# A change to a kernel

A Trainium2 kernel in raw Bass. Each change is traced through the code before it is run; then its result is given, and at the end why.

## The inputs

From the reference program:

~~~python
D_MODEL = 1024
BATCH = 1
SEQ = 1024
DEPTH = 1
D_MIX = 2 * D_MODEL
D_CONV = D_MIX // 2
D_LRU = D_MIX - D_CONV
CONV_GROUPS = 8
LRU_HEADS = 8
LRU_HEAD_DIM = D_LRU // LRU_HEADS
CONV_KERNEL = 31
SHORT_CONV = 4
LRU_C = 8.0
D_IN = 3 * D_CONV + 2 * D_LRU
EPS = 1e-6
GRID_W = 64
CTX_LEN = 256
N_MIXERS = 2
M_HEADS = 4
M_DV = D_MODEL // M_HEADS
M_DK = M_DV // 2
M_CHUNK = 128
M_PROJ = 2 * M_HEADS * M_DK + 2 * M_HEADS * M_DV + 4 * M_HEADS
F_GROUPS = 8
F_GROUP_DIM = D_MODEL // F_GROUPS
FFN_DIM = 2816
CONV_W = 3
_drawn_inputs = setup_inputs
def setup_inputs(seed=0):
    out = dict(first_inputs(seed))
    for name, value in second_inputs(seed + 1).items():
        if name != "x":
            out[name + "_2"] = value
    return out
def setup_inputs(seed=0):
    import zlib
    import numpy as np
    out = dict(_drawn_inputs(seed))
    spreads = {}
    factors = {'dw_b': 3.961,
     'cln_b': 6.651,
     'pw2_b': 3.675,
     'br': 8.0,
     'bi': 5.924,
     'ffn_conv_b_2': 7.823}
    for name, (base, spread) in spreads.items():
        noise = np.random.default_rng([zlib.crc32(name.encode()), seed]).standard_normal(out[name].shape)
        drawn = base * np.exp(spread * noise) if base else spread * noise
        out[name] = __import__('jax').numpy.asarray(drawn.astype(out[name].dtype))
    for name, factor in factors.items():
        out[name] = (out[name] * factor).astype(out[name].dtype)
    return out
~~~

## The kernel

This version passes the check below. Parts that the changes do not touch are left out, as marked.

~~~python
from contextlib import ExitStack
import concourse.bass as bass
from concourse import mybir
F32 = mybir.dt.float32
F32R = mybir.dt.float32r
ALU = mybir.AluOpType
ACT = mybir.ActivationFunctionType
ds = bass.ds
P = 128
EPS = 1e-6
BIG = 1e30
GRID = 64
def block_pair_kernel(nc, A, out):
    x, ctx = A["x"][0], A["ctx_2"][0]
    SEQ, D = x.shape
    CTX = ctx.shape[0]
    KD = D // P
    NT = SEQ // P
# ... lines 19 to 23 left out
    HEADS, DK, DV = 4, P, D // 4
    ALL = CTX + SEQ
    NCH = ALL // P
    HQ = HEADS * DK
    MP = A["m_in_w_2"].shape[2]
# ... lines 29 to 33 left out
    ada_w, m_in_w, m_out_w = A["ada_w_2"][0], A["m_in_w_2"][0], A["m_out_w_2"][0]
# ... lines 35 to 42 left out
    proj_d = dram("proj_d", [MP, ALL])
# ... lines 44 to 69 left out
    place("m_in_b", vec(A["m_in_b_2"][0][0:GATE_ROW]), GATE_ROW // P)
# ... lines 71 to 73 left out
    with ExitStack() as ctxs:
# ... lines 75 to 79 left out
        shared = {}
        def share(total, *events):
            at_count = 0
            for name, n in events:
                shared[name] = (total, at_count)
# ... lines 85 to 93 stand in the diff
            share(f"{a}_then_{b}", (a, n), (b, 0))
        share("pool_stage", ("msum_zero", 1), ("pads_zero", 1))
        def ev(name):
            name = shared.get(name, (name, 0))[0]
            if name not in sems:
                sems[name] = sem(name)
            return sems[name]
# ... lines 101 to 104 left out
        def at(name, n):
            return ev(name), n + (1 if name in BEGIN_AT_ONE else shared.get(name, (name, 0))[1])
        XH = sb("XH", [P, KD, SEQ], F32R)
        XL = sb("XL", [P, KD, SEQ], F32R)
        XCH = sb("XCH", [P, KD, CTX], F32R)
        XCL = sb("XCL", [P, KD, CTX], F32R)
# ... lines 111 to 113 left out
        B1 = sb("B1", [P, KD, SEQ])
        B2 = sb("B2", [P, KD, SEQ])
# ... lines 116 to 121 left out
        ident = sb("ident", [P, P])
# ... lines 123 to 127 left out
        SC = sb("SC", [P, 9, KD])
        eps = sb("eps", [P, 1])
        ones = sb("ones", [P, 1])
        small = sb("small", [P, 6, 16])
# ... lines 132 to 137 left out
        PS = [ctxs.enter_context(nc.psum_tensor(f"PS{b}", [P, SEQ], F32)) for b in range(4)]
        lxpad = SCR[:, VP:VP + LP]
        T = [SCR[:, 0:SEQ], SCR[:, VP:VP + SEQ]] + [SCR[:, VP + LP + SEQ * n:VP + LP + SEQ * (n + 1)] for n in range(5)]
        LS = T[0][:, 0:5 * 2 * HEADS * ALL // P].rearrange("p (q w) -> p q w", q=5)
        b2 = B2[:].rearrange("p k t -> p (k t)")
        b1 = B1[:].rearrange("p k t -> p (k t)")
        ls_t, sg_t, vc_t, th_t, cs_t = (b2[:, n * D:(n + 1) * D] for n in range(3, 8))
        ada_t = b2[:, 0:3 * D].rearrange("p (k n) -> p k n", k=KD)
# ... lines 146 to 151 left out
        late_acc = b1[:, 2 * ALL:2 * ALL + LATE * HALF]
        xsH = XCH[:].rearrange("p k t -> p (k t)")[:, 0:SEQ]
        xsL = XCL[:].rearrange("p k t -> p (k t)")[:, 0:SEQ]
        PIECE = 4 * P
        PIECES = 3 * D // PIECE
        mod_in = [B1[:, 4 * h:4 * h + 4, :].rearrange("p a (b n) -> p (a b) n", n=PIECE) for h in range(2)]
        MOD_PS = PS[2][:, SEQ // 2:SEQ // 2 + 3 * KD]
        LATE_PS = PS[2][:, SEQ // 2:SEQ // 2 + LATE * BLOCKS]
# ... lines 160 to 165 stand in the diff
        def act_tile(n):
            return B1[:, n, :] if n < KD else act_in_t[n % 4]
        def pcol(name, k=0):
            return PV[:, ds(k + col[name], 1)]
        def pvec(name, n):
            return PV[:, col[name]:col[name] + n]
        RF, RI, RB, RM, RZ, RO = (b2[0:36, ALL * n:ALL * (n + 1)] for n in range(6))
        UN = [b1[0:36, ALL * n:ALL * (n + 1)] for n in range(2, 6)] + [RB]
        stage = [b1[:, ALL * n:ALL * (n + 1)] for n in range(2)]
        RQ = [RI, RF, RO, RZ, RM]
        M = []
        for d, flat in enumerate((b1, b2)):
# ... lines 178 to 183 left out
            loaded = [("q", HQ, HEADS), ("k", HQ, HEADS), ("v", D, D // P), ("U", HQ, HEADS), ("M", HQ, HEADS)]
            n_loaded = sum(n for _, n, _ in loaded)
            m["slots"] = []
            for slot, (buf, off) in enumerate(((flat, 0), (SCR, d * n_loaded))):
# ... lines 188 to 204 left out
        hi_done, lo_done, unit_used = sem("hi_done"), sem("lo_done"), sem("unit_used")
        taken = [sem("psum_taken0"), sem("psum_taken1")]
        gates_in = ev("gate_weights_landed")
        class Product:
            unit, tile = 0, 0
            def __init__(self, n, units=None, tiles=None):
                self.U, self.T, self.n = Product.unit, Product.tile, n
                Product.unit += units or n
                Product.tile += tiles or n
                self.end = Product.unit + 2
        L1 = Product(KD, 6 * KD, 6 * KD)
# ... lines 216 to 226 left out
            return 2 * KD + 4 * i + 1
        def cs_unit(i):
            return 2 * KD + 4 * i + 2
        def gate_unit(i):
# ... lines 231 to 236 stand in the diff
        STORES = [(1 + Gx.n - n + 1) // 2 for n in range(2)]
        G5 = Product(KD)
        G6 = Product(2 * KF)
        down = [(k, min(KD, KF - k)) for k in range(0, KF, KD)]
        G7 = [Product(KD) for _ in down]
        LAST_UNIT = Product.unit
        def cols_of(w, k0, kc, c):
            return w[k0 * P:(k0 + kc) * P, :].rearrange("(k p) n -> p k n", p=P)[:, :, ds(c, P)]
# ... lines 245 to 257 left out
            def link(self, ins):
                self.sig(ins)
                self.wait()
        def bc(a, n):
            return a.rearrange("p (h o) -> p h o", o=1).to_broadcast([a.shape[0], a.shape[1], n])
        def recurrence(eng, prepare, heads, step=None, steps=0):
# ... lines 264 to 286 left out
        def _(sp):
            def unit(U, slot, src, kc=KD):
                sp.wait_ge(lo_done, U + 1)
                sp.dma_start(raw[slot][:, 0:kc, :], src).then_inc(landed[slot], 16)
            for name in BEGIN_AT_ONE:
                sp.sem_inc(ev(name), 1)
            sp.wait_ge(*at("stage_zero", 1))
# ... lines 294 to 296 left out
            sp.wait_ge(*at("rms", 1))
            for q in range(PIECES):
# ... lines 299 to 301 left out
                if q == 1:
                    sp.wait_ge(*at("xT_sb", NT))
                    sp.dma_start(xT_d.rearrange("(k p) t -> p k t", p=P), B2[:]).then_inc(ev("xT_out"), 16)
# ... lines 305 to 325 left out
            sp.dma_start(ctxT_d.rearrange("(k p) t -> p k t", p=P),
                         SCR[:, VP:VP + 2 * SEQ].rearrange("p (k t) -> p k t", k=KD)).then_inc(ev("ctxT_out"), 16)
# ... lines 328 to 369 left out
            with sp.Fori(0, KD // 2) as i:
                for s in range(2):
                    unit(G2.U + 2 * i + s, s, cols_of(pw2_w, 0, KD, 2 * P * i + s * P))
                    cs_load(2 * i + s, s, i)
            for s in range(2):
                unit(G3.U + s, s, cols_of(w_out, 0, KD, s * P))
# ... lines 376 to 382 left out
            with sp.Fori(0, KD // 2 - 1) as i:
                for s in range(2):
                    unit(G3.U + 2 + 2 * i + s, s, cols_of(w_out, 0, KD, 2 * P * i + (2 + s) * P))
                    sp.wait_ge(*at(f"res_free{s}", i + 1))
                    sp.dma_start(T[s], xT_d[ds(2 * P * i + (2 + s) * P, P), :]).then_inc(ev(f"res_in{s}"), 16)
            def proj_unit(t, s):
                unit(GxG.U + t, (GxG.U + s) % 2, cols_of(m_in_w, 0, KD, MP - P if isinstance(t, int) and t == 0 else t * P + -P))
            def proj_store(t, s, ctx=False):
                sp.wait_ge(*at("proj_sb", t + 1))
                c0 = 0 if ctx else CTX
# ... lines 393 to 399 stand in the diff
                sp.wait_ge(*at("x2_sb", k + 2))
                sp.dma_start(x2_d.rearrange("(k p) t -> p k t", p=P)[:, k:k + 2, :], B2[:, k:k + 2, :]).then_inc(ev("x2_out"), 16)
            W = ALL // 16
            sp.wait_ge(*at("proj_out0", 16))
            for d in range(2):
# ... lines 405 to 410 stand in the diff
            for t in range(4, 6):
                proj_unit(t, t % 2)
                proj_store(t - 2, t % 2)
            sp.wait_ge(*at("lf_sb", 1))
# ... lines 415 to 418 left out
            for t in range(6, Q_TILES + 3):
                proj_unit(t, t % 2)
                proj_store(t - 2, t % 2)
            def rows_store():
                sp.wait_ge(*at("rows_sb", 1))
                for q, (f, b) in enumerate(zip(RQ, UN)):
                    for d, r in enumerate((f[0:HEADS, :], b[32:32 + HEADS, :])):
# ... lines 426 to 430 left out
                if h >= 2:
                    sp.wait_ge(*at("late_summed", h - 1))
                c = HALF * (EARLY + h)
                sp.dma_start(late_t[h % 2], ada_w.rearrange("(k p) n -> p k n", p=P)[:, :, c:c + HALF]).then_inc(ev(f"late_in{h % 2}"), 16)
# ... lines 435 to 441 stand in the diff
                    late_load(h)
                    h += 1
            assert h == LATE
            for t in range(Gx.n - 1, Gx.n + 1):
                unit(GxG.U + t + 2, (GxG.U + t) % 2, cols_of(m_out_w, 0, KD, (t - Gx.n + 1) * P))
                proj_store(t, t % 2)
# ... lines 448 to 453 left out
            def chunk_load(n, d, slot, outputs=True):
                m = M[d]["slots"][slot]
                if not isinstance(n, int) or n >= 2:
                    sp.wait_ge(*at(f"chunk_free{d}", n + -1))
                c = chunk_of(n, d) * P
                r0 = 0 if outputs else HQ
                sp.dma_start(m["qkv" if outputs else "kv"],
                             proj_d[r0:2 * HQ + D, :].rearrange("(h p) t -> p h t", p=P)[:, :, ds(c, P)]).then_inc(ev(f"chunk_in{d}{slot}"), 16)
                r = NCOL + 2 * HEADS * d
                sp.dma_start(m["UM"], rows_d[r:r + 2 * HEADS, ds(c, P)].rearrange("(o h) t -> o h t", o=1)
                             .to_broadcast([P, 2 * HEADS, P])).then_inc(ev(f"chunk_in{d}{slot}"), 16)
# ... lines 465 to 536 left out
        def _(pool):
# ... lines 538 to 542 left out
            pool.sem_inc(lo_done, 2)
            nc.gpsimd.memset(ident[:], 0.0).then_inc(step.sem, 1)
            nc.gpsimd.memset(avg[:], 1.0 / D).then_inc(step.sem, 1)
            nc.gpsimd.memset(mask[0][:], 0.0).then_inc(step.sem, 1)
            nc.gpsimd.memset(mask[1][:], 0.0).then_inc(step.sem, 1)
            nc.gpsimd.memset(eps[:], EPS).then_inc(step.sem, 1)
# ... lines 549 to 597 left out
            def low_tiles(g, n=None):
                n = n or g.n
                if n >= 2:
                    with pool.Fori(0, n // 2) as i:
                        for s in range(2):
                            low(g.U + 1 + 2 * i + s, (g.U + 1 + s) % 2)
                if n % 2:
                    low(g.U + n, (g.U + n) % 2)
# ... lines 606 to 610 left out
            low_tiles(G1b)
            low_tiles(G2)
            pool.wait_ge(*at("xl_G2", KD))
            nc.gpsimd.memset(T[4], 0.0).then_inc(ev("ssq_ok"), 1)
            nc.gpsimd.memset(T[6], 0.0).then_inc(ev("ssq_ok"), 1)
            def x1_sums(i, n=2):
                for s in range(2):
# ... lines 618 to 620 left out
                    pool.wait_ge(*at("sq_ok", 2 * i + s + 1))
                    pool.wait_ge(*at("ssq_ok", 2 * (2 * i + s) + 2))
                    tt(T[4], T[4], T[3], ALU.add).then_inc(ev("ssq_ok"), 1)
                    tt(T[6], T[6], T[5], ALU.add).then_inc(ev("ssq_ok"), 1)
            x1_sums(0)
# ... lines 626 to 631 stand in the diff
                m = M[d]["slots"][slot]
                pool.wait_ge(*at("w_ok", 2 * j + (2 * NC + d + 1)))
                pool.wait_ge(*at("dc_ps", HEADS * 2 * j + HEADS * (2 * NC + d - 1)))
                tt(M[d]["q2"], m["q"], m["U"], ALU.mult).then_inc(ev("q2_ok"), 1)
            with pool.Fori(0, NT // 2) as i:
# ... lines 637 to 639 left out
            def read_low(c, s):
# ... lines 641 to 644 left out
                pool.sem_inc(ev(f"low_sb{s}"), 1)
            low(G5.U + 1, (G5.U + 1) % 2)
            with pool.Fori(0, NT // 2 - 1) as i:
# ... lines 648 to 687 left out
        def _(act):
            step = Chain(act, "act_step")
            f = nc.scalar.activation
            def high(U, slot, kc=KD):
                act.wait_ge(landed[slot], U // 2 * 16 + 16)
                act.wait_ge(unit_used, U + 1)
                f(wh[slot][:, 0:kc, :], raw[slot][:, 0:kc, :], ACT.Copy).then_inc(hi_done, 1)
            def high_at(base, i, kc=KD):
                act.wait_ge(landed[base % 2], 16 * i + 16 * (base // 2 + 1))
                act.wait_ge(unit_used, 2 * i + (base + 1))
                f(wh[base % 2][:, 0:kc, :], raw[base % 2][:, 0:kc, :], ACT.Copy).then_inc(hi_done, 1)
            def second(g, kc=KD):
                high_at(g.U + 1, 0, kc)
            def tiles(g, evac, opened=True, kc=KD, kc_next=KD):
                def pair(i, first, kcs):
                    for s in range(2):
# ... lines 704 to 707 left out
                        if evac:
                            act.wait_ge(unit_used, 2 * i + (g.U + s + 3))
# ... lines 710 to 717 left out
            act.dma_start(ctx_t, ctx.rearrange("(c p) d -> p c d", p=P)).then_inc(ev("ctx_tok"), 16)
# ... lines 719 to 725 left out
            f(small[:, 1, 0:NT + NC], small[:, 0, 0:NT + NC], ACT.Sqrt, scale=1.0 / D, bias=eps[:]).then_inc(ev("rms"), 1)
            act.wait_ge(*at("pv", 1))
# ... lines 728 to 730 left out
            f(lam4[:, 1, :], lam4[:, 0, :], ACT.Exp, scale=-1.0).then_inc(ev("lam_e"), 1)
            high(0, 0)
            second(L1)
            act.wait_ge(*at("mod_ok", 1))
            for k in range(KD):
                act.wait_ge(*at("h_t", k + 1))
                f(XH[:, k, :], T[5 + k % 2], ACT.Identity, bias=MOD[:, k:k + 1]).then_inc(ev("xh_L1"), 1)
            act.wait_ge(*at("pj", 1))
            act.wait_ge(*at("ctxT_out", 16))
            act.wait_ge(*at("xT_out", 16))
            def hi(U):
# ... lines 742 to 746 left out
                act.wait_ge(unit_used, U + 1)
                f(wh[U % 2][:, 0:kc, :], raw[U % 2][:, 0:kc, :], ACT.Copy).then_inc(hi_done, 1)
            def done(U):
                act.wait_ge(unit_used, U + 3)
            def pj(i, n):
                return PJ[:, i, TAPS + SHORT + n:TAPS + SHORT + n + 1]
            def lx_evac(i):
# ... lines 754 to 756 left out
                f(lxpad[:, SHORT - 1:SHORT - 1 + SEQ], PS[1][:], ACT.Copy).then_inc(ev("lx_sb"), 1)
                act.wait_ge(*at("lx_sb", i + 1))
                act.sem_inc(taken[1], 1)
            for j in range(KD):
# ... lines 761 to 764 left out
                f(sg_t, PS[0][:], ACT.Sigmoid).then_inc(taken[0], 1)
# ... lines 766 to 769 left out
                act.sem_inc(taken[1], 1)
            hi(lx_unit(0) + 2)
            lx_evac(0)
            for i in range(KD):
# ... lines 774 to 779 left out
                act.sem_inc(taken[0], 1)
# ... lines 781 to 788 left out
                act.sem_inc(taken[1], 1)
# ... lines 790 to 793 left out
                f(r_t, PS[2][:], ACT.Sigmoid, bias=pj(i, 2)).then_inc(ev("r_ok"), 1)
                f(i_t, PS[0][:], ACT.Sigmoid, bias=pj(i, 3)).then_inc(ev("i_ok"), 1)
                act.wait_ge(*at("i_ok", i + 1))
                act.sem_inc(taken[0], 1)
# ... lines 798 to 800 left out
                f(th_t, r_t, ACT.Tanh, scale=pj(i, 5)).then_inc(ev("th_raw"), 1)
                f(a_t, r_t, ACT.Exp, scale=pj(i, 4)).then_inc(ev("a_ok"), 1)
# ... lines 803 to 805 left out
                f(r_t, r_t, ACT.Copy, bias=1.0).then_inc(ev("th_ok"), 1)
                act.wait_ge(*at("m2", i + 1))
                f(th_t, th_t, ACT.Sqrt).then_inc(ev("mult_ok"), 1)
# ... lines 809 to 811 left out
            for k in range(KD):
                act.wait_ge(*at(f"lru_in{k % 2}", 16 * (k // 2 + 1)))
                if k == 0:
                    act.wait_ge(unit_used, L1.end)
# ... lines 816 to 821 left out
            for g, k0 in ((G1a, 0), (G1b, KD // 2)):
                tiles(g, lambda t, ps, tk: f(B2[:, ds(t + k0, 1), :].rearrange("p a t -> p (a t)"), ps[:], ACT.Copy).then_inc(tk, 1), g is G1a)
            second(G2)
            act.wait_ge(*at("var_ps", 1))
            f(small[:, 1, 0:NT], PS[3][:, 0:NT], ACT.Sqrt, bias=eps[:]).then_inc(ev("ln_sd"), 1)
            for k in range(KD):
# ... lines 828 to 832 left out
                step.link(f(T[2 + k % 2], B1[:, k, :], ACT.Silu, scale=pcol("cln_g", k), bias=pcol("cln_b", k)))
                if k == 0:
                    act.wait_ge(unit_used, G1b.end)
                f(XH[:, k, :], T[2 + k % 2], ACT.Copy).then_inc(ev("xh_G2"), 1)
            tiles(G2, None)
            def x_used(before, release, k, kc=KD):
                if k < kc - 1:
                    act.wait_ge(*at(release, k + 1))
                else:
                    act.wait_ge(unit_used, before.end)
# ... lines 843 to 846 left out
                x_used(G2, "x_used_G2", k)
                f(XH[:, k, :], B1[:, k, :], ACT.Copy).then_inc(ev("xh_G3"), 1)
            def x1_squares(i, s0=0, s1=2):
                for s in range(s0, s1):
# ... lines 851 to 856 stand in the diff
                    f(T[3], x1, ACT.Square)
                    f(T[5], x1, ACT.Square, scale=pcol("final_g", t)).then_inc(ev("sq_ok"), 1)
            x1_squares(0, 0, 1)
            act.wait_ge(*at("ctx_in", 16))
            act.wait_ge(*at("sc_ok", 1))
# ... lines 862 to 874 stand in the diff
            def proj(t, s, bias, ctx=False, fn=ACT.Identity, scale=None):
                b = (PAIR + s) % 2
                act.wait_ge(unit_used, t + (GxG.U + 3))
                act.wait_ge(*at(f"proj_out{s}", 8 * t + -8 * s))
                if ctx:
                    step.sig(f(stage[s][:, 0:CTX], PS[2 + s][:, 0:CTX], fn, bias=bias))
                step.sig(f(stage[s][:, CTX:ALL], PS[b][:], fn, bias=bias))
                step.wait()
                if scale is not None:
                    step.link(f(stage[s][:, CTX:ALL], stage[s][:, CTX:ALL], ACT.Copy, scale=scale))
                act.sem_inc(ev("proj_sb"), 1)
                act.sem_inc(taken[b], 1)
            def proj_pairs(first, n, ctx=False, fn=ACT.Identity):
                with act.Fori(0, n // 2) as i:
                    step.loop(i, 2 if fn == ACT.Identity and not ctx else 4)
# ... lines 890 to 896 stand in the diff
            for t in range(1, Q_TILES + 1):
                if t >= 2:
                    high_at(GxG.U + t + 1, 0)
                proj(t, t % 2, pcol("m_in_b", t - 1))
                if t == 3:
# ... lines 902 to 908 stand in the diff
            def weights(k, slot, d, seq):
                m = M[d]["slots"][slot]
                n, x, j, y = indices(k, slot, d)
                act.wait_ge(*at(f"chunk_in{d}{slot}", 32 * k + 32))
# ... lines 913 to 917 left out
                act.wait_ge(*at("rec_zero", 1))
                f(M[d]["va"][:, :, 0:DV], PS[1][:].rearrange("p (h e) -> p h e", h=HEADS), ACT.Copy).then_inc(ev("va_ok"), 1)
            def heads(k, slot, d, seq):
# ... lines 921 to 929 left out
                act.sem_inc(ev(f"h_sb{d}"), 1)
            recurrence(act, weights, heads)
            def read_ssq(c, s):
# ... lines 933 to 940 left out
                f(small[:, 4, HEADS * s:HEADS * (s + 1)], small[:, 3, HEADS * s:HEADS * (s + 1)], ACT.Sqrt, scale=1.0 / DV, bias=eps[:]).then_inc(ev("hrms"), 1)
            def gate_load(c, s):
                act.dma_start(T[s].rearrange("p (k t) -> p k t", k=KD),
                              proj_d[GATE_ROW - D:GATE_ROW, :].rearrange("(k p) t -> p k t", p=P)[:, :, ds(P * c + CTX, P)]).then_inc(ev(f"o_in{s}"), 16)
# ... lines 945 to 967 left out
            def y_tiles(i, opened=False):
                if opened:
                    high_at(G5.U + 2, i)
                for s in range(2):
# ... lines 972 to 975 left out
                    act.wait_ge(unit_used, 2 * i + (G5.U + s + 3))
# ... lines 977 to 981 left out
                    act.sem_inc(taken[b], 1)
# ... lines 983 to 986 left out
            act.wait_ge(*at("stat2_ps", 1))
            f(small[:, 1, 0:NT], PS[2][:, 0:NT], ACT.Sqrt, bias=eps[:]).then_inc(ev("n2_sd"), 1)
            for k in range(KD):
# ... lines 990 to 992 left out
                f(T[2 + k % 2], B2[:, k, :], ACT.Square).then_inc(ev("xsq_ok"), 1)
            act.wait_ge(*at("xsq_used", KD))
            act.wait_ge(*at("n2_done", 1))
            f(T[6], PS[3][:], ACT.Sqrt, bias=eps[:]).then_inc(ev("n3_sd"), 1)
            for k in range(KD):
                act.wait_ge(*at("h2_t", k + 1))
                if k == 0:
                    act.wait_ge(unit_used, G5.end)
                f(XH[:, k, :], T[2 + k % 2], ACT.Identity, bias=ADA[:, 3 * KD + k, 0:1]).then_inc(ev("xh_G6"), 1)
            def ffn_tile(j, opened=False):
                high_at(G6.U + 2 if opened else G6.U + 1, j)
                b = G6.T % 2
                act.wait_ge(unit_used, 2 * j + (G6.U + 3))
# ... lines 1006 to 1008 left out
                f(T[1], PS[b][:], ACT.Identity, scale=pcol("ffn_conv_w", j + KF), bias=pcol("ffn_conv_b_2", j)).then_inc(ev("g_sb"), 1)
                act.wait_ge(*at("g_sb", 2 * j + 2))
                act.sem_inc(taken[b], 1)
# ... lines 1012 to 1045 left out
            act.wait_ge(*at("stat4_ps", 1))
            f(small[:, 1, 0:NT], PS[2][:, 0:NT], ACT.Sqrt, bias=eps[:]).then_inc(ev("n4_sd"), 1)
# ... lines 1048 to 1053 left out
        def _(pe):
# ... lines 1055 to 1069 left out
            def tile(U, slot, ps, tk, nth, kc=KD, X=(XH, XL), n=SEQ, **kw):
                pe.wait_ge(lo_done, U + 3)
                pe.wait_ge(tk, nth + 1)
                product(ps, slot, kc, X, n, **kw).then_inc(unit_used, 1)
            def opening(g, ready, kc=KD, before=0):
                pe.wait_ge(lo_done, g.U + 4)
                for s in range(2):
                    pe.wait_ge(taken[(g.T + s) % 2], (g.T + s) // 2 + 1)
                for k in range(kc):
                    pe.wait_ge(*at(ready, before + k + 1))
                    for s in range(2):
                        w, ps = (g.U + s) % 2, PS[(g.T + s) % 2]
                        for n, (W, Y) in enumerate(((wh[w], XH), (wl[w], XH), (wh[w], XL))):
                            for c in range(0, SEQ, 512):
                                last = mm(ps[:, c:c + 512], W[:, k, :], Y[:, k, c:c + 512], start=(k == 0 and n == 0), stop=(k == kc - 1 and n == 2))
                        if k == kc - 1:
                            last.then_inc(unit_used, 1)
            def tiles(g, opened=True, **kw):
                with pe.Fori(1 if opened else 0, g.n // 2) as i:
                    for s in range(2):
                        b = (g.T + s) % 2
                        tile(2 * i + (g.U + s), (g.U + s) % 2, PS[b], taken[b], i + (g.T + s) // 2, **kw)
            def group(g, ready=None, before=0, release=None, kc=KD, opened=False):
                def nth_tile(t, i, **kw):
                    b = (g.T + t) % 2
                    tile(2 * i + (g.U + t), (g.U + t) % 2, PS[b], taken[b], i + (g.T + t) // 2, kc, **kw)
# ... lines 1096 to 1098 left out
                with pe.Fori(1, g.n // 2 - 1) as i:
                    for s in range(2):
                        nth_tile(s, i)
                nth_tile(g.n - 2, 0)
                nth_tile(g.n - 1, 0, release=release)
            def stat(ps, *srcs, event):
                for c in range(0, SEQ, 512):
# ... lines 1106 to 1116 stand in the diff
            pe.sem_inc(taken[0], 1)
            pe.sem_inc(taken[1], 1)
            pe.wait_ge(*at("consts", 3))
            for c in range(NT):
                if c % 2 == 0:
# ... lines 1122 to 1124 left out
                for k in range(KD):
                    last = nc.tensor.transpose(PS[c % 2][:, k * P:(k + 1) * P], B1[:, c, k * P:(k + 1) * P], ident[:])
                last.then_inc(ev("xT_ps"), 1)
            pe.wait_ge(*at("stage_in", 16 * len(stage_rows)))
            for t in range(NST):
                last = nc.tensor.transpose(PS[2][:, t * P:(t + 1) * P], SCR[:, t * P:(t + 1) * P], ident[:])
            last.then_inc(ev("stage_ps"), 1)
            pe.wait_ge(*at("diag", 1))
            for c in range(2):
                last = mm(PS[3][:, 512 * c:512 * c + 512], avg[:], T[3][:, 512 * c:512 * c + 512], start=True, stop=True)
            last.then_inc(ev("r_ps"), 1)
            pe.wait_ge(*at("ctxn", 1))
# ... lines 1137 to 1140 left out
            last.then_inc(ev("ctxT_ps"), 1)
            pe.wait_ge(*at("pv", 1))
# ... lines 1143 to 1155 left out
            def gates(i):
# ... lines 1157 to 1159 left out
                pe.wait_ge(taken[0], KD + 2 * i + 2)
# ... lines 1161 to 1167 left out
                last.then_inc(unit_used, 1)
            opening(L1, "xl_L1")
            for U in range(2, 2 * KD):
                tile(U, U % 2, PS[U % 2], taken[U % 2], U // 2)
            tile(lx_unit(0), 0, PS[1], taken[1], KD)
            for i in range(KD):
                tile(ls_unit(i), 1, PS[0], taken[0], KD + 2 * i)
                if 1 <= i <= EARLY:
                    ada(i - 1)
                tile(cs_unit(i), 0, PS[1], taken[1], KD + 2 * i + 1)
                gates(i)
                if i + 1 < KD:
                    tile(lx_unit(i + 1), 0, PS[1], taken[1], KD + 2 * i + 2)
# ... lines 1181 to 1184 left out
            pe.wait_ge(*at("ada_sb", EARLY))
            stat(PS[2], msum_t, event="mean_ps")
            tiles(G1b, False)
            pe.wait_ge(*at("var_ok", 1))
            token_stat(PS[3], T[5], sums="var_ps", diag="ln_diag", event="ln_r")
# ... lines 1190 to 1205 stand in the diff
                tile(GxG.U + t, (GxG.U + t) % 2, PS[(GxG.T + t) % 2], taken[(GxG.T + t) % 2], (GxG.T + t) // 2)
            def proj_pairs(first, n, ctx):
                with pe.Fori(0, n // 2) as i:
                    for u in range(2):
                        t = first + u
                        b, w = (GxG.T + t) % 2, (GxG.U + t) % 2
                        if ctx:
                            pe.wait_ge(lo_done, 2 * i + (GxG.U + t + 3))
# ... lines 1214 to 1220 stand in the diff
                last = mm(LATE_PS[:, c:c + 1], late_acc[:, c * P:(c + 1) * P], ones[:], start=True, stop=True)
            last.then_inc(ev("late_ps"), 1)
            proj_pairs(Q_TILES + KV_TILES + KD - 1, 2, False)
            DC = [PS[2][:, 512:512 + VW], PS[0][:, 512:512 + VW]]
            DEN = PS[0][:, SEQ - HEADS:SEQ]
            pe.wait_ge(taken[0], (G5.T + 1) // 2 + 1)
            pe.wait_ge(taken[1], G5.T // 2 + 1)
            pe.wait_ge(*at("gate_rows_in", 16))
            for c in range(NCH):
                last = nc.tensor.transpose(PS[1][:, NCOL * c:NCOL * (c + 1)], ROWS[:, P * c:P * (c + 1)], ident[0:NCOL, 0:NCOL])
            last.then_inc(ev("cols_ps"), 1)
            def transposes(k, slot, d, seq):
# ... lines 1233 to 1235 left out
                if isinstance(x, int) and x == 0:
                    pe.wait_ge(*at("cols_sb", 1))
                pe.wait_ge(*at("kw_ok", x))
                for h in range(HEADS):
                    nc.tensor.transpose(PS[0][:, h * P:(h + 1) * P], m["k"][:, h, :], ident[:])
# ... lines 1241 to 1290 left out
            for c in range(2):
                pe.wait_ge(*at("xl_r", (c + 1) * NT // 2))
                for s in range(2):
                    if c == 0:
                        pe.wait_ge(*at(f"yT_free{(G5.T + s) % 2}", NT // 2))
                    w, ps = (G5.U + s) % 2, PS[(G5.T + s) % 2]
# ... lines 1297 to 1300 left out
                    if c == 1:
                        last.then_inc(unit_used, 1)
# ... lines 1303 to 1326 left out
        def _(dve):
# ... lines 1328 to 1340 left out
            V.memset(SCR[:, 0:NST * P], 0.0).then_inc(ev("stage_zero"), 1)
            for c in range(NT):
                dve.wait_ge(*at("xT_ps", c + 1))
                V.tensor_copy(B2[:, :, c * P:(c + 1) * P], PS[c % 2][:].rearrange("p (k t) -> p k t", k=KD)).then_inc(ev("xT_sb"), 1)
            dve.wait_ge(*at("stage_ps", 1))
            V.tensor_copy(PV[:], PS[2][:, 0:NST * P]).then_inc(ev("pv"), 1)
            dve.wait_ge(*at("rms", 1))
            dve.wait_ge(*at("consts", 3))
            def diagonals(dst, n, event):
                step.link(V.reciprocal(small[:, 2, 0:n], small[:, 1, 0:n]))
                step.link(V.tensor_scalar(small[:, 3, 0:NT], small[:, 2, 0:NT], float(D), None, ALU.mult))
                V.tensor_tensor(dst.rearrange("p (c t) -> p c t", t=P), ident[:].rearrange("p (o t) -> p o t", o=1).to_broadcast([P, NT, P]),
                                bc(small[:, 3, 0:NT], P), ALU.mult).then_inc(ev(event), 1)
# ... lines 1354 to 1357 left out
            dve.sem_inc(ev("ctxn"), 1)
# ... lines 1359 to 1369 left out
            dve.wait_ge(*at("ctxT_ps", 1))
# ... lines 1371 to 1374 left out
            dve.sem_inc(ev("ctxT_sb"), 1)
            dve.wait_ge(*at("pv", 1))
            dve.wait_ge(*at("lam_e", 1))
# ... lines 1378 to 1390 left out
            dve.sem_inc(ev("pj"), 1)
# ... lines 1392 to 1399 left out
            dve.sem_inc(ev("mod_ok"), 1)
            dve.wait_ge(*at("r_ps", 1))
# ... lines 1402 to 1405 left out
            for k in range(KD):
                if k >= 2:
                    dve.wait_ge(*at("xl_L1", k - 1))
                V.scalar_tensor_tensor(out=T[5 + k % 2], in0=B2[:, k, :], scalar=SC[:, 0, k:k + 1], in1=PS[3][:], op0=ALU.mult, op1=ALU.mult).then_inc(ev("h_t"), 1)
# ... lines 1410 to 1449 left out
            def products(acc, w, v, event):
# ... lines 1451 to 1455 left out
                ins.then_inc(ev(event), 1)
# ... lines 1457 to 1482 left out
            stt = V.scalar_tensor_tensor
# ... lines 1484 to 1486 left out
            dve.sem_inc(ev("sc_ok"), 1)
            conv_steps(CONV_AT[KD], KD * STEPS)
            dve.wait_ge(*at("mean_ps", 1))
# ... lines 1490 to 1497 left out
            dve.sem_inc(ev("var_ok"), 1)
            dve.wait_ge(*at("ln_sd", 1))
            diagonals(T[6], NT, "ln_diag")
            dve.wait_ge(*at("ln_r", 1))
# ... lines 1502 to 1509 left out
            def tiles(g, evac, n=None, first=0, end=None):
                end = end or g.n // 2
                def pair(i):
                    for s in range(2):
                        b = (g.T + s) % 2
                        dve.wait_ge(unit_used, 2 * i + (g.U + s + 3))
# ... lines 1516 to 1527 left out
            def g2(t, s, i, ps, tk):
# ... lines 1529 to 1532 left out
                dve.sem_inc(tk, 1)
                dve.sem_inc(ev(f"cs_free{s}"), 1)
            dve.wait_ge(*at("xl_G2", KD))
            tiles(G2, g2, None, 0, KD // 2 - 1)
            def g2_last(s):
                b = (G2.T + s) % 2
                dve.wait_ge(unit_used, G2.U + KD + s + 1)
# ... lines 1540 to 1548 left out
            def g3(t, s, i, ps, tk):
                row = B2[:, ds(t, 1), :].rearrange("p a t -> p (a t)")
                step.link(V.tensor_tensor(T[2], ps[:], row, ALU.add))
                dve.sem_inc(tk, 1)
                dve.wait_ge(*at(f"res_in{s}", 16 * i + 16))
                stt(out=row, in0=T[2], scalar=SC[:, 1, :][:, ds(t, 1)], in1=T[s], op0=ALU.mult, op1=ALU.add).then_inc(ev("x1_ok"), 1)
                dve.wait_ge(*at("x1_ok", t + 1))
                dve.sem_inc(ev(f"res_free{s}"), 1)
            tiles(G3, g3, 1, 0, 1)
            dve.wait_ge(*at("ctx_in", 16))
            for k in range(KD):
                tmp = T[2][:, 0:CTX]
                step.link(V.tensor_scalar(tmp, cn[:, k, :], SC[:, 4, k:k + 1], ADA[:, k, 1:2], ALU.mult, ALU.add))
                dve.wait_ge(*at("xh_c", k + 1))
# ... lines 1563 to 1588 stand in the diff
            dve.wait_ge(*at("f_e", 1))
            log1p(LS[:, 1, :], LS[:, 2, :], LS[:, 3, :], LS[:, 4, :])
            stt(out=LS[:, 0, :], in0=LS[:, 0, :], scalar=0.0, in1=LS[:, 4, :], op0=ALU.min, op1=ALU.subtract).then_inc(ev("lf_sb"), 1)
            def reverse(dst, src):
                for a, b in ((0, CTX), (CTX, ALL)):
                    step.link(V.tensor_copy(dst[32:32 + HEADS, a:b], src[32:32 + HEADS, a:b][:, ::-1]))
# ... lines 1595 to 1614 left out
            dve.sem_inc(ev("rows_sb"), 1)
# ... lines 1616 to 1634 left out
            dve.sem_inc(ev("rec_zero"), 1)
# ... lines 1636 to 1642 left out
            def weigh(k, slot, d, seq):
                m, w = M[d]["slots"][slot], M[d]
                n, x, j, y = indices(k, slot, d)
                if seq:
                    dve.wait_ge(*at(f"chunk_in{d}{slot}", 32 * k + 32))
                    step.link(V.tensor_tensor(m["M"], m["M"], bc(col(COLS, 0, n, d), P), ALU.subtract))
                    stt(out=m["M"], in0=m["M"], scalar=0.0, in1=mask[d][:].rearrange("p (o t) -> p o t", o=1).to_broadcast([P, HEADS, P]), op0=ALU.max, op1=ALU.add).then_inc(ev("d_ok"), 1)
                dve.wait_ge(*at("t_ps", x + 1))
                V.tensor_tensor(w["kw"], PS[0][:, 0:HQ].rearrange("p (h n) -> p h n", h=HEADS), bc(col(ECOL, 1, n, d), P), ALU.mult).then_inc(ev("kw_ok"), 1)
                if seq:
                    dve.wait_ge(*at("s_ps", y + 1))
                    dve.wait_ge(*at("e_ok", y + 1))
                    V.tensor_tensor(w["p"], PS[2][:, 0:HQ].rearrange("p (h n) -> p h n", h=HEADS), m["M"], ALU.mult).then_inc(ev("p_ok"), 1)
            def heads(k, slot, d, seq):
                n, x, j, y = indices(k, slot, d)
                if seq:
# ... lines 1659 to 1663 left out
                    V.reciprocal(r, r).then_inc(ev("rec_ok"), 1)
# ... lines 1665 to 1672 left out
                dve.sem_inc(ev(f"chunk_free{d}"), 1)
            recurrence(dve, weigh, heads, step, 4 * 3)
            def read_sum(c, s, i):
                dve.wait_ge(*at(f"h_in{s}", 32 * i + 32))
                row = B1[:, ds(c, 1), :]
                V.tensor_tensor(row, row, B2[:, ds(c, 1), :], ALU.add).then_inc(ev("hs_ok"), 1)
            def read_norm(c, s, i):
# ... lines 1680 to 1684 left out
                V.tensor_tensor(HN[s].rearrange("p (h e) -> p h e", h=HEADS), B1[:, ds(c, 1), :].rearrange("p a (h e) -> p (a h) e", h=HEADS),
                                bc(small[:, 5, HEADS * s:HEADS * (s + 1)], DV), ALU.mult).then_inc(ev("hn_ok"), 1)
            def read_gate(c, s, i):
# ... lines 1688 to 1692 left out
                dve.sem_inc(ev(f"yT_free{s}"), 1)
# ... lines 1694 to 1713 left out
            dve.wait_ge(*at("n2_sd", 1))
            diagonals(T[6], NT, "n2_diag")
            dve.wait_ge(*at("n2_r", 1))
            for k in range(KD):
# ... lines 1718 to 1720 left out
                stt(out=B2[:, k, :], in0=B1[:, k, :], scalar=SC[:, 6, k:k + 1], in1=T[k % 2], op0=ALU.mult, op1=ALU.add).then_inc(ev("x3_sb"), 1)
            dve.sem_inc(ev("n2_done"), 1)
            dve.wait_ge(*at("n3_sd", 1))
# ... lines 1724 to 1728 left out
            for k in range(KD):
                if k >= 2:
                    dve.wait_ge(*at("xl_G6", k - 1))
                stt(out=T[2 + k % 2], in0=B2[:, k, :], scalar=SC[:, 7, k:k + 1], in1=T[6], op0=ALU.mult, op1=ALU.mult).then_inc(ev("h2_t"), 1)
# ... lines 1733 to 1745 left out
            def ffn_act(j, dst):
                b = (G6.T + 1) % 2
                dve.wait_ge(unit_used, 2 * j + (G6.U + 4))
                dve.wait_ge(*at("ffn_silu", j + 1))
                V.tensor_tensor(dst, PS[b][:], T[3], ALU.mult).then_inc(ev("act_sb"), 1)
                dve.wait_ge(*at("act_sb", j + 1))
                dve.sem_inc(taken[b], 1)
# ... lines 1753 to 1773 left out
            for g, (k0, kc) in enumerate(down):
                if g:
                    down_low(g, 0, kc)
                def down_evac(t, s, i, ps, tk, g=g):
# ... lines 1778 to 1781 left out
                    dve.sem_inc(tk, 1)
                tiles(G7[g], down_evac)
            dve.wait_ge(*at("n4_sd", 1))
            diagonals(T[6], NT, "n4_diag")
            dve.wait_ge(*at("n4_r", 1))
            for c in range(2):
                half = slice(c * SEQ // 2, (c + 1) * SEQ // 2)
                for k in range(KD):
                    step.link(V.tensor_tensor(B1[:, k, half], B1[:, k, half], PS[2][:, half], ALU.mult))
                    stt(out=B1[:, k, half], in0=B1[:, k, half], scalar=SC[:, 8, k:k + 1], in1=B2[:, k, half], op0=ALU.mult, op1=ALU.add).then_inc(ev("fin_ok"), 1)
# ... lines 1792 to 1811 left out
~~~

## The check

Each version is built for the chip and then run in the instruction-level simulator with its race detector on. The run must end, and the outputs must be finite and agree with the reference within bounds. A version can fail by a data race, a semaphore race, a deadlock, NaN or inf, wrong values, a read of memory that it has not written, or a refusal by the build. The simulator fills memory that was never written with NaN and refuses most reads of bytes that still belong to an earlier tile.

## Change 1, to the kernel above

~~~diff
--- before.py
+++ after.py
@@ -85,9 +85,9 @@
                 at_count += n
         share("x_high", ("xh_L1", KD), ("xh_G1", KD), ("xh_G2", KD), ("xh_G3", KD), ("xh_c", KD), ("xh_Gx", KD), ("xh_r", NT), ("xh_G6", KD), ("xh_G7", KF))
         share("x_low", ("xl_L1", KD), ("xl_G1", KD), ("xl_G2", KD), ("xl_G3", KD), ("xl_c", KD), ("xl_Gx", KD), ("xl_r", NT), ("xl_G6", KD), ("xl_G7", KF))
-        share("dve_stage", *((n, 1) for n in ("stage_zero", "pv", "diag", "ctxn", "pj", "mod_ok", "sc_ok", "var_ok", "ln_diag", "n1_ms", "lf_sb", "rows_sb", "rec_zero", "n2_diag", "n2_done", "n4_diag")))
-        share("pe_stage", *((n, 1) for n in ("stage_ps", "r_ps", "ctxT_ps", "mean_ps", "var_ps", "ln_r", "stat1_ps", "stat1_ps2", "stat2_ps", "n2_r", "stat4_ps", "n4_r")))
-        share("act_stage", *((n, 1) for n in ("rms", "lam_e", "ln_sd", "n1_sd2", "n1_sd1", "f_e", "n2_sd", "n3_sd", "n4_sd")))
+        share("dve_stage", *((n, 1) for n in ("stage_zero", "pv", "diag", "ctxn", "pj", "mod_ok", "sc_ok", "var_ok", "ln_diag", "n1_ms", "n1_diag", "n1_diag1", "n1_copy", "lf_sb", "rows_sb", "rec_zero", "n2_diag", "n2_done", "n4_diag")))
+        share("pe_stage", *((n, 1) for n in ("stage_ps", "r_ps", "ctxT_ps", "mean_ps", "var_ps", "ln_r", "stat1_ps", "stat1_ps2", "n1_r2", "n1_r1", "stat2_ps", "n2_r", "stat4_ps", "n4_r")))
+        share("act_stage", *((n, 1) for n in ("rms", "lam_e", "ln_sd", "n1_sd1", "n1_sd2", "f_e", "n2_sd", "n3_sd", "n4_sd")))
         for a, b, n in (("xsh", "w_ok", KD), ("xsl", "va_ok", KD), ("i_ok", "kw_ok", KD), ("r_ok", "t_ps", KD), ("th_ok", "e_ok", KD),
                         ("m2", "q2_ok", KD), ("mult_ok", "d_ok", KD), ("lx_sb", "s_ps", KD), ("ls_sb", "den_ps", KD), ("a_ok", "num_ps", KD),
                         ("xT_sb", "hs_ok", NT)):
@@ -160,6 +160,7 @@
         cn = B1[:, 4:6, :].rearrange("p a (b t) -> p (a b) t", t=CTX)
         xs_t, r_t, i_t, a_t, msum_t = T[2:7]
         lru_t = (T[2], T[1])
+        kctx = b1[:, 2 * ALL:2 * ALL + HQ // P * CTX].rearrange("p (h t) -> p h t", t=CTX)
         ctx_t = SCR[:, VP + LP + 3 * SEQ:].rearrange("p (c d) -> p c d", c=NC)
         HN = T[4:6]
         act_in_t = (T[4], T[5], T[6], T[1])
@@ -231,6 +232,7 @@
             return 2 * KD + 4 * i + 3
         G1a, G1b = Product(KD // 2), Product(KD // 2)
         G2, G3 = Product(KD), Product(KD)
+        CX = Product(HQ // P)
         GxG, Gx = Product(1), Product(GATE_ROW // P)
         Q_TILES, KV_TILES = HQ // P, (HQ + D) // P
         PAIR = GxG.T % 2
@@ -393,7 +395,13 @@
                 dst, src = (proj_d[GATE_ROW:MP, c0:ALL], stage[s][P - 4 * HEADS:P, c0:ALL]) if isinstance(t, int) and t == 0 else \
                     (proj_d[ds(t * P + -P, P), c0:ALL], stage[s][:, c0:ALL])
                 sp.dma_start(dst, src).then_inc(ev(f"proj_out{s}"), 16)
-            for t in range(4):
+            for t in range(CX.n):
+                unit(CX.U + t, (CX.U + t) % 2, cols_of(m_in_w, 0, KD, HQ + P * t))
+            for t in range(2):
+                proj_unit(t, t % 2)
+            sp.wait_ge(*at("kctx_sb", CX.n))
+            sp.dma_start(proj_d[HQ:2 * HQ, 0:CTX].rearrange("(h p) t -> p h t", p=P), kctx).then_inc(ev("kctx_out"), 16)
+            for t in range(2, 4):
                 proj_unit(t, t % 2)
             proj_store(0, 0, True)
             for k in range(0, KD, 2):
@@ -405,6 +413,7 @@
                 r = GATE_ROW + (2 * d + 1) * HEADS
                 sp.dma_start(LS[64 * d:64 * d + 64, 0, :], proj_d[r:r + HEADS, :].rearrange("h (a w) -> (h a) w", w=W)).then_inc(ev("f_in"), 16)
             sp.wait_ge(*at("x2_out", 16 * KD // 2))
+            sp.wait_ge(*at("kctx_out", 16))
             sp.dma_start(RI[0:HEADS, :], proj_d[GATE_ROW:GATE_ROW + HEADS, :]).then_inc(ev("rows_in"), 16)
             sp.dma_start(UN[0][32:32 + HEADS, :], proj_d[GATE_ROW + 2 * HEADS:GATE_ROW + 3 * HEADS, :]).then_inc(ev("rows_in"), 16)
             proj_store(1, 1)
@@ -435,7 +444,7 @@
             h = 0
             for t in range(Q_TILES + 1, Gx.n - 1):
                 proj_unit(t + 2, t % 2)
-                proj_store(t, t % 2, t <= Q_TILES + KV_TILES)
+                proj_store(t, t % 2, 2 * Q_TILES < t <= Q_TILES + KV_TILES)
                 if t == Q_TILES + 4:
                     rows_store()
                 if t >= Q_TILES + 6 and h < LATE:
@@ -626,6 +635,7 @@
             with pool.Fori(1, KD // 2 - 1) as i:
                 x1_sums(i)
             x1_sums(KD // 2 - 1, n=1)
+            low_tiles(CX)
             low_tiles(GxG)
             low_tiles(Gx)
             def q2(j, d, slot):
@@ -851,6 +861,8 @@
                     if not (isinstance(i, int) and i == 0 and s == 0):
                         high_at(G3.U + 1 + s, i)
                     t = 2 * i + s
+                    if isinstance(i, int) and t == KD - 1:
+                        high_at(CX.U + 1, 0)
                     act.wait_ge(*at("x1_ok", t + 1))
                     act.wait_ge(*at("ssq_ok", 2 * t + 2))
                     x1 = B2[:, ds(t, 1), :].rearrange("p a t -> p (a t)")
@@ -862,13 +874,21 @@
             for k in range(KD):
                 f(XCH[:, k, :], cn[:, k, :], ACT.Identity, scale=SC[:, 4, k:k + 1], bias=ADA[:, k, 1:2]).then_inc(ev("xh_c"), 1)
             x1_squares(0, 1, 2)
-            with act.Fori(1, KD // 2) as i:
+            with act.Fori(1, KD // 2 - 1) as i:
                 x1_squares(i)
-            high_at(Gx.U, 0)
-            act.wait_ge(*at("n1_ms", 1))
-            f(T[1], T[1], ACT.Sqrt).then_inc(ev("n1_sd2"), 1)
-            act.wait_ge(*at("stat1_ps", 1))
-            f(T[3], PS[2][:], ACT.Sqrt, bias=eps[:]).then_inc(ev("n1_sd1"), 1)
+            x1_squares(KD // 2 - 1)
+            for t in range(CX.n):
+                b = (CX.T + t) % 2
+                act.wait_ge(unit_used, CX.U + t + 3)
+                f(kctx[:, t, :], PS[b][:, 0:CTX], ACT.Identity, bias=pcol("m_in_b", Q_TILES + t)).then_inc(ev("kctx_sb"), 1)
+                act.wait_ge(*at("kctx_sb", t + 1))
+                act.sem_inc(taken[b], 1)
+                high_at(CX.U + t + 2, 0)
+                if t == 1:
+                    act.wait_ge(*at("stat1_ps", 1))
+                    f(small[:, 1, 0:NT], PS[2][:, 0:NT], ACT.Sqrt, bias=eps[:]).then_inc(ev("n1_sd1"), 1)
+                    act.wait_ge(*at("n1_ms", 1))
+                    f(small[:, 1, NT:2 * NT], small[:, 2, NT:2 * NT], ACT.Sqrt).then_inc(ev("n1_sd2"), 1)
             for k in range(KD):
                 act.wait_ge(*at("x2n", k + 1))
                 f(XH[:, k, :], T[4 + k % 2], ACT.Identity, bias=ADA[:, k, 0:1]).then_inc(ev("xh_Gx"), 1)
@@ -890,7 +910,7 @@
                     for u in range(2):
                         high_at(GxG.U + first + u + 1, i)
                         proj(2 * i + (first + u), (first + u) % 2, pcol("m_in_b", 2 * i + (first + u - 1)), ctx, fn,
-                             None if ctx else pcol("m_norm_g_2", 2 * i + u))
+                             pcol("m_norm_g_2", 2 * i + u) if fn == ACT.Sigmoid else None)
                 step.done(n // 2)
             high_at(GxG.U + 2, 0)
             proj(0, 0, pcol("gate_b"), True)
@@ -902,7 +922,8 @@
                     act.wait_ge(*at("f_in", 32))
                     step.link(f(LS[:, 1, :], LS[:, 0, :], ACT.Abs))
                     f(LS[:, 1, :], LS[:, 1, :], ACT.Exp, scale=-1.0).then_inc(ev("f_e"), 1)
-            proj_pairs(Q_TILES + 1, KV_TILES, True)
+            proj_pairs(Q_TILES + 1, Q_TILES)
+            proj_pairs(2 * Q_TILES + 1, KV_TILES - Q_TILES, True)
             proj_pairs(Q_TILES + KV_TILES + 1, KD, False, ACT.Sigmoid)
             act.wait_ge(*at("cols_sb", 1))
             f(ECOL, COLS[:, :, 2 * HEADS:NCOL], ACT.Exp).then_inc(ev("ecol"), 1)
@@ -1106,11 +1127,13 @@
                     for n, src in enumerate(srcs):
                         last = mm(ps[:, c:c + 512], avg[:], src[:, c:c + 512], start=(n == 0), stop=(n == len(srcs) - 1))
                 last.then_inc(ev(event), 1)
-            def token_stat(ps, *srcs, sums, diag, event):
+            def token_sums(ps, *srcs, event):
                 for c in range(NT):
                     for n, src in enumerate(srcs):
                         last = mm(ps[:, c:c + 1], src[:, P * c:P * (c + 1)], avg[:, 0:1], start=(n == 0), stop=(n == len(srcs) - 1))
-                last.then_inc(ev(sums), 1)
+                last.then_inc(ev(event), 1)
+            def token_stat(ps, *srcs, sums, diag, event):
+                token_sums(ps, *srcs, event=sums)
                 pe.wait_ge(*at(diag, 1))
                 stat(ps, T[6], event=event)
             pe.sem_inc(unit_used, 2)
@@ -1190,16 +1213,23 @@
             opening(G2, "xl_G2")
             group(G2, release="x_used_G2", opened=True)
             group(G3, "xl_G3")
-            pe.wait_ge(*at("ssq_ok", 2 * KD))
-            pe.wait_ge(*at("sq_ok", KD))
-            stat(PS[2], T[4], T[3], event="stat1_ps")
-            stat(PS[3], T[6], T[5], event="stat1_ps2")
+            pe.wait_ge(*at("xl_c", KD))
+            for t in range(CX.n):
+                if t == 2:
+                    pe.wait_ge(*at("ssq_ok", 2 * KD))
+                    pe.wait_ge(*at("sq_ok", KD))
+                    for q, srcs in enumerate(((T[4], T[3]), (T[6], T[5]))):
+                        token_sums(PS[2][:, SEQ // 2 * q:SEQ // 2 * q + NT], *srcs, event=("stat1_ps", "stat1_ps2")[q])
+                b = (CX.T + t) % 2
+                tile(CX.U + t, (CX.U + t) % 2, PS[b], taken[b], (CX.T + t) // 2, X=(XCH, XCL), n=CTX)
+            pe.wait_ge(*at("n1_diag", 1))
+            stat(PS[3], T[6], event="n1_r2")
+            pe.wait_ge(*at("n1_diag1", 1))
+            stat(PS[2], T[3], event="n1_r1")
             def ctx_product(s, w):
                 return product(PS[2 + s][:, 0:CTX], w, KD, (XCH, XCL), CTX)
             pe.wait_ge(lo_done, GxG.U + 3)
-            pe.wait_ge(*at("xl_c", KD))
-            pe.wait_ge(*at("n1_sd1", 1))
-            pe.wait_ge(*at("n1_ms", 1))
+            pe.wait_ge(*at("n1_copy", 1))
             ctx_product(0, GxG.U % 2)
             opening(GxG, "xl_Gx")
             for t in range(2, Q_TILES + 1):
@@ -1214,7 +1244,8 @@
                             pe.wait_ge(taken[b], i + ((GxG.T + t) // 2 + 1))
                             ctx_product(t % 2, w)
                         tile(2 * i + (GxG.U + t), w, PS[b], taken[b], i + (GxG.T + t) // 2)
-            proj_pairs(Q_TILES + 1, KV_TILES, True)
+            proj_pairs(Q_TILES + 1, Q_TILES, False)
+            proj_pairs(2 * Q_TILES + 1, KV_TILES - Q_TILES, True)
             proj_pairs(Q_TILES + KV_TILES + 1, KD - 2, False)
             pe.wait_ge(*at("late_summed", LATE))
             for c in range(LATE * BLOCKS):
@@ -1563,26 +1594,33 @@
                 V.tensor_tensor(XCL[:, k, :], tmp, XCH[:, k, :].bitcast(F32), ALU.subtract).then_inc(ev("xl_c"), 1)
                 dve.wait_ge(*at("xl_c", k + 1))
             tiles(G3, g3, 1, 1)
-            dve.wait_ge(*at("stat1_ps", 1))
-            step.link(V.tensor_scalar(T[1], PS[2][:], EPS, EPS, ALU.add, ALU.mult))
+            dve.wait_ge(*at("n1_sd1", 1))
+            ms2 = small[:, 2, NT:2 * NT]
+            step.link(V.tensor_scalar(ms2, PS[2][:, 0:NT], EPS, EPS, ALU.add, ALU.mult))
             dve.wait_ge(*at("stat1_ps2", 1))
-            step.link(V.tensor_tensor(T[1], T[1], PS[3][:], ALU.add))
-            dve.sem_inc(ev("n1_ms"), 1)
+            V.tensor_tensor(ms2, ms2, PS[2][:, SEQ // 2:SEQ // 2 + NT], ALU.add).then_inc(ev("n1_ms"), 1)
             dve.wait_ge(*at("n1_sd2", 1))
-            step.link(V.reciprocal(T[1], T[1]))
+            step.link(V.reciprocal(small[:, 4, 0:2 * NT], small[:, 1, 0:2 * NT]))
+            step.link(V.tensor_scalar(small[:, 3, 0:2 * NT], small[:, 4, 0:2 * NT], float(D), None, ALU.mult))
+            for dst, q, event in ((T[6], 1, "n1_diag"), (T[3], 0, "n1_diag1")):
+                V.tensor_tensor(dst.rearrange("p (c t) -> p c t", t=P), ident[:].rearrange("p (o t) -> p o t", o=1).to_broadcast([P, NT, P]),
+                                bc(small[:, 3, NT * q:NT * (q + 1)], P), ALU.mult).then_inc(ev(event), 1)
+            dve.wait_ge(*at("n1_r2", 1))
             def x_low(k):
                 dve.wait_ge(*at("xh_Gx", k + 1))
                 stt(out=XL[:, k, :], in0=T[4 + k % 2], scalar=ADA[:, k, 0:1], in1=XH[:, k, :].bitcast(F32), op0=ALU.add, op1=ALU.subtract).then_inc(ev("xl_Gx"), 1)
             for k in range(KD):
                 if k >= 2:
                     dve.wait_ge(*at("xl_Gx", k - 1))
-                stt(out=T[4 + k % 2], in0=B2[:, k, :], scalar=SC[:, 5, k:k + 1], in1=T[1], op0=ALU.mult, op1=ALU.mult).then_inc(ev("x2n"), 1)
+                stt(out=T[4 + k % 2], in0=B2[:, k, :], scalar=SC[:, 5, k:k + 1], in1=PS[3][:], op0=ALU.mult, op1=ALU.mult).then_inc(ev("x2n"), 1)
                 dve.wait_ge(*at("x2n", k + 1))
+                if k == 0:
+                    dve.wait_ge(*at("n1_r1", 1))
+                    V.tensor_copy(T[0], PS[2][:]).then_inc(ev("n1_copy"), 1)
                 if k >= 1:
                     x_low(k - 1)
             x_low(KD - 1)
-            dve.wait_ge(*at("n1_sd1", 1))
-            step.link(V.reciprocal(T[0], T[3]))
+            dve.wait_ge(*at("n1_copy", 1))
             for k in range(KD):
                 stt(out=B2[:, k, :], in0=B2[:, k, :], scalar=pcol("final_g", k), in1=T[0], op0=ALU.mult, op1=ALU.mult).then_inc(ev("x2_sb"), 1)
             dve.wait_ge(*at("f_in", 32))
~~~

### Trace

1. The diff, in order.
   - `dve_stage` gains `n1_diag`, `n1_diag1`, `n1_copy`. `pe_stage` gains `n1_r2`, `n1_r1`. `act_stage` swaps `n1_sd1` and `n1_sd2`.
   - `kctx` is a new view of `b1`. `CX` is a new product of 4 units before `GxG`.
   - SP loads 4 CX units, stores `kctx` to `proj_d`, waits on `kctx_out` before the row loads, and narrows the ctx store condition.
   - Pool gets `low_tiles(CX)`.
   - ACT takes the last squares out of the Fori, evacuates CX, and takes square roots on `small`. `proj_pairs` is split and its scale rule changes.
   - PE splits out `token_sums`, adds CX tiles on PS[0]/PS[1], and writes sums into PS[2] and broadcasts into PS[3], PS[2].
   - DVE builds its statistics on `small`, diagonals in T[6] and T[3], and a copy to T[0].

2. Shared stage counts. DVE issues n1_ms, n1_diag, n1_diag1, n1_copy, then lf_sb, which is the list order. PE issues stat1_ps, stat1_ps2, n1_r2, n1_r1, which matches. ACT issues n1_sd1 then n1_sd2, matching the swapped list. Each semaphore is raised by one engine, so no foreign increment meets these waits.

3. Unit numbers. L1 takes 48, G1a and G1b 4 each, G2 and G3 8 each. So G3.U=64, CX.U=CX.T=72, GxG.U=76, Gx.U=77. The shift is 4, so every slot parity stays.

4. ACT high parts. The last square, i=3, s=1, does `high_at(G3.U + 2, 3)`, which is unit 72: landed 16*3+16*34=592=37*16, right for unit 72. `high_at(CX.U + 1, 0)` is unit 73 and waits unit_used 74, meaning tiles through 71 are done. In the CX loop t=0..3 gives units 74, 75, 76, 77, each needing unit_used t+75, the value just waited for. Unit 77 was the removed `high_at(Gx.U, 0)`. No unit is skipped or repeated, and the next is `high_at(GxG.U + 2, 0)`, unit 78.

5. Pool low parts. `low_tiles(CX)` does units 73..76 and `low_tiles(GxG)` does 77. Unit 72 takes the place the first GxG unit had in the x1 section, whose low lines are left out. The opening of GxG waits lo_done 80, which is 2 plus units 0..77. It is reached.

6. Could SP block ACT? SP issues CX 72..75, then `proj_unit(0)` and `proj_unit(1)` (76, 77), and only then waits `kctx_sb` 4. Unit 76 waits lo_done 77 (low of 74), whose high is made at t=0. Unit 77 waits the low of 75, from t=1. ACT at t=1 also waits stat1_ps and n1_ms. PE gives the sums before tile 74, after ssq_ok 16 and sq_ok 8, both finished before the ACT CX loop ends: squares come first on ACT, and Pool sums 7 tiles (2+14=16). DVE needs only n1_sd1 and stat1_ps2. The cycle is open.

7. `taken`. Each starts at 1 and tiles 0..71 add 36, giving 37. Tile 72 waits 37, 73 waits 37, 74 and 75 wait 38, and GxG waits 39. ACT adds one per CX tile, following evacuation through `kctx_sb`. This matches.

8. Does `kctx` hit live bytes? It is b1 columns 2560..3583. `stage` ends at 2560 and `cn` begins at 4096. Old B1 readers for G3 fed XH and XL, which PE used before unit_used reached 75. UN[0] spans 2560..3839 and is loaded on SP after `kctx_out` 16, the full count the Trainium skill's DMA page requires. `late_acc` also starts at 2560 but comes after the rows. Any other early writer of these bytes would be in lines left out.

9. PSUM. The sums go to PS[2] columns 0..7 and 512..519. Each PS tensor is 4 KiB, so these are two banks. ACT reads columns 0..7, and DVE reads them only after n1_sd1, so the two readers are apart. Meanwhile PE writes the other bank, which the Trainium skill's PSUM page allows. Each column's group closes before the next `start`, so cleared bits do no harm. PS[3] is written after n1_diag and PS[2] again after n1_diag1, both behind DVE's reads. `ctx_product(0)` waits n1_copy. PS[3] is next written by a ctx product after all eight xl_Gx, behind the last x2n read.

10. Scratch. T[6] and T[3] are overwritten after stat1_ps2, so PE has read T[3..6]. T[4], T[5] at k=0,1 are free likewise. T[0] is written at k=0 after the final residual reads on DVE. LS over T[0] is loaded only after x2_sb 8, so the scaling loop has read it.

11. Values. The sum gives ms1 per token; sd1=sqrt(ms1+eps). ms2=(ms1+eps)*eps+second sum, as before. `small` is [P, 6, 16] and 2*NT=16 fits. The reciprocal times D on a diagonal, multiplied by avg=1/D, returns 1/sd in every partition. q=1 goes to T[6] and PS[3] for x2n, q=0 to T[3], PS[2] and T[0] for x2. The pairing is right.

12. Context keys. Weight columns HQ+128t, bias index 4+t and rows HQ..2HQ agree, as projection tile 5+t uses column 4+t. Tiles 5..8 now store from CTX; 9..16 store ctx too: 8 < t <= 16. ACT pairs (5,4), (9,8), (17,8) and PE pairs (5,4), (9,8), (17,6) then 2 agree on ctx. Keys carry no scale because the rule now tests Sigmoid. `step.loop` counts 2 for Identity without ctx, matching one signal per tile. Chunk loads on SP follow its own kctx_out wait.

13. Shapes. CX calls `tile(..., X=(XCH, XCL), n=CTX)` with the whole PS[b], while `ctx_product` slices to CTX. Whether `product` bounds its output by n is in lines left out; both `tile` and `product` take an n, so nothing printed contradicts it. XCH and XCL are complete after xl_c 8. The two new semaphores meet an unseen total.

14. No printed line leads to a failure. The riskiest new access is `kctx` under UN[0], closed by the `kctx_out` wait; after it come the PS[2] sums, closed by n1_sd1 and n1_diag1. The remaining doubt is the unprinted body of `product`. The forecast is a pass.

Verdict before the run: it passes the check (chance of passing: 83 in 100).

### Result

The version passed the check.

## Why change 1 passed

A near version failed with a data race:

~~~text
PsumBankConflict: PSUM bank conflict (core 0): DVE READ(PS2) and the earlier PE WRITE(PS2) both use PSUM bank 4, partitions 0-31, and nothing orders them: the earlier instruction is PE instruction #3402 and engine DVE is only synchronized with PE instructions through #3392.
Prior Instruction I-7073 :  PE Matmult out=[dt.float32@PS2_set+12:[[1024, 128], [1, 1]]] in=[dt.float32@avg_set:[[128, 128], [1, 1]], dt.float32@SCR_set+5668:[[7204, 128], [1, 128]]] start_tensor_calc=False stop_tensor_calc=True tile_size=(128, 128) tile_position=(0, 0) 
[cut]
~~~

From that version to this one:

~~~diff
--- before.py
+++ after.py
@@ -1220,5 +1220,5 @@
                     pe.wait_ge(*at("sq_ok", KD))
                     for q, srcs in enumerate(((T[4], T[3]), (T[6], T[5]))):
-                        token_sums(PS[2][:, NT * q:NT * (q + 1)], *srcs, event=("stat1_ps", "stat1_ps2")[q])
+                        token_sums(PS[2][:, SEQ // 2 * q:SEQ // 2 * q + NT], *srcs, event=("stat1_ps", "stat1_ps2")[q])
                 b = (CX.T + t) % 2
                 tile(CX.U + t, (CX.U + t) % 2, PS[b], taken[b], (CX.T + t) // 2, X=(XCH, XCL), n=CTX)
@@ -1595,10 +1595,9 @@
                 dve.wait_ge(*at("xl_c", k + 1))
             tiles(G3, g3, 1, 1)
-            dve.wait_ge(*at("stat1_ps", 1))
+            dve.wait_ge(*at("n1_sd1", 1))
             ms2 = small[:, 2, NT:2 * NT]
             step.link(V.tensor_scalar(ms2, PS[2][:, 0:NT], EPS, EPS, ALU.add, ALU.mult))
             dve.wait_ge(*at("stat1_ps2", 1))
-            V.tensor_tensor(ms2, ms2, PS[2][:, NT:2 * NT], ALU.add).then_inc(ev("n1_ms"), 1)
-            dve.wait_ge(*at("n1_sd1", 1))
+            V.tensor_tensor(ms2, ms2, PS[2][:, SEQ // 2:SEQ // 2 + NT], ALU.add).then_inc(ev("n1_ms"), 1)
             dve.wait_ge(*at("n1_sd2", 1))
             step.link(V.reciprocal(small[:, 4, 0:2 * NT], small[:, 1, 0:2 * NT]))
~~~

The easiest place to break is PS[2]. It holds two sets of sums while PE, ACT and DVE all touch it.

In the near version both sets lay in one bank, at `NT * q`. The matmul in the message writes column 12, which is q=1, c=4, with T[5] as source. It is #3402, ten matmuls after #3392, likely the one carrying `stat1_ps`. The DVE read is likely the `tensor_scalar` on `PS[2][:, 0:NT]`, released by `stat1_ps` alone. Different columns do not help. The message names bank 4, and the Trainium skill's PSUM page says two engines may not use one bank and quadrant at once.

Here `SEQ // 2 * q` puts the second set at column 512, byte 2048 of the tensor, in the next bank. While PE writes there, ACT and DVE read columns 0 to 7. DVE reads columns 512 to 519 only after `stat1_ps2`.

ACT and DVE would also meet on the first bank. `dve.wait_ge(*at("n1_sd1", 1))`, now ahead of the `tensor_scalar`, orders them; no run shows that pair failing alone (not run).

PE's later tiles go to PS[0] and PS[1]. Its next writes to PS[3] and PS[2] wait for `n1_diag` and `n1_diag1`, which DVE raises after its reads of the sums.

On a chip. No chip run of this version is shown, and a pass in the simulator leaves that open.

The trace in hindsight. The forecast was right. Step 9 decided it: it named the two banks, the order of ACT's read before DVE's through `n1_sd1`, and the later writes behind the diagonals. Step 14 ranked `kctx` under UN[0] as the riskiest access and the PS[2] sums second; the near run shows the sums were the sharper place, and step 14 omitted the bank split that step 9 had given.

Step 13 rested on the left-out body of `product`, step 5 on left-out Pool low lines, and step 8 on possible left-out writers of B1. The pass settles these for the simulator: the narrow CX product gave correct values and no race was reported.

To carry over. When small statistics from several matmul groups share a PSUM tensor and are read before the last group ends, check the bank of each group and every pair of engines on that bank, readers against readers included; disjoint columns do not separate them.
